# A change to a kernel

A Trainium2 kernel in raw Bass. Each change is traced through the code before it is run; then its result is given, and at the end why.

## The inputs

From the reference program:

~~~python
D_MODEL = 1024
BATCH = 1
SEQ = 256
DEPTH = 2
N_MIXERS = 2
N_ATTN_LAYERS = (DEPTH + 1) // 2
N_SGU_LAYERS = DEPTH // 2
N_HEADS = 16
N_KV_HEADS = 4
HEAD_DIM = 64
Q_PER_KV = N_HEADS // N_KV_HEADS
WINDOW = 128
BLOCK = 128
Q_DIM = N_HEADS * HEAD_DIM
KV_DIM = N_KV_HEADS * HEAD_DIM
QKV_DIM = Q_DIM + 2 * KV_DIM
ALIBI_MAX_BIAS = 8.0
CHUNK = 128
SGU_HALF = 3 * D_MODEL
N_SGU_GROUPS = 8
SGU_GROUP_DIM = SGU_HALF // N_SGU_GROUPS
D_FF = 2816
CONV_WIDTH = 3
EPS = 1e-6
DEPTH_2 = 1
D_SSM = D_MODEL
SSM_HEAD_DIM = 64
SSM_HEADS = D_SSM // SSM_HEAD_DIM
SSM_GROUPS = 2
SSM_STATE = 128
CONV_WIDTH_2 = 5
D_XBC = D_SSM + 2 * SSM_GROUPS * SSM_STATE
ATTN_HEAD_DIM = 64
ATTN_HEADS = D_MODEL // ATTN_HEAD_DIM
ATTN_KV_HEADS = 4
D_ATTN = ATTN_HEADS * ATTN_HEAD_DIM
D_KV = ATTN_KV_HEADS * ATTN_HEAD_DIM
D_MIX = D_SSM + D_ATTN
D_FF_2 = 4 * D_MODEL
IN_SIZES = (D_SSM, D_XBC, 2 * SSM_HEADS, D_ATTN, D_KV, D_KV)
D_IN = sum(IN_SIZES)
_drawn_inputs = setup_inputs
def setup_inputs(seed=0):
    out = dict(first_inputs(seed))
    for name, value in second_inputs(seed + 1).items():
        if name != "x":
            out[name + "_2"] = value
    return out
def setup_inputs(seed=0):
    import zlib
    import numpy as np
    out = dict(_drawn_inputs(seed))
    spreads = {}
    factors = {'sgu_ln_g': 3.365,
     'sgu_ln_b': 8.0,
     'ffn_conv_b': 3.192,
     'conv_b_2': 8.0,
     'd_skip_2': 5.5,
     'ssm_norm_2': 2.898,
     'attn_sink_2': 8.0,
     'norm_mlp_post_2': 3.059}
    for name, (base, spread) in spreads.items():
        noise = np.random.default_rng([zlib.crc32(name.encode()), seed]).standard_normal(out[name].shape)
        drawn = base * np.exp(spread * noise) if base else spread * noise
        out[name] = __import__('jax').numpy.asarray(drawn.astype(out[name].dtype))
    for name, factor in factors.items():
        out[name] = (out[name] * factor).astype(out[name].dtype)
    return out
~~~

## The kernel

This version passes the check below. Parts that the changes do not touch are left out, as marked.

~~~python
import math
from collections import namedtuple
import concourse.bass as bass
import numpy as np
from concourse import mybir
F32 = mybir.dt.float32
F32R = mybir.dt.float32r
ACT = mybir.ActivationFunctionType
ALU = mybir.AluOpType
AX = mybir.AxisListType
P = 128
SEQ = 256
TT = SEQ // P
D = 1024
KT = D // P
EPS = 1e-6
HEADS, KV_HEADS, DH = 16, 4, 64
REP = HEADS // KV_HEADS
QT = HEADS * DH // P
KVT = KV_HEADS * DH // P
QKT = QT + KVT
QK_ORDER = [t for g in range(KVT) for t in (QT + g, *range(REP * g, REP * g + REP))]
HEAD_AT = [REP * (2 * (t // REP) + half) + t % REP for t in range(QT) for half in range(2)]
SLOPE = [2.0 ** (-8.0 * (h + 1) / HEADS) for h in HEAD_AT]
FT = 2816 // P
SG = 3072
SGT = SG // P
SGC = SG // 512
GROUPS = 8
XT = 1536 // P
MT = 4096 // P
RING = 6
WARM_FIRST, WARM = 2, 4
HELD = 4
UNIT = 1024
# ... lines 36 to 38 left out
N_SGV = N_FFN0 + 3 * FT
N_SGU = N_SGV + 4 * SGC
N_SGO = N_SGU + SGT
N_FFN1 = N_SGO + SGT
N_MIX = N_FFN1 + 3 * FT
N_Z = N_MIX + XT + QT + KVT + 2
N_WO2 = N_Z + KT
N_MLP = N_WO2 + 2 * KT
UNITS = N_MLP + 2 * MT
# ... lines 48 to 54 left out
M_SINK1, M_SINK2, M_BV, M_DTB, M_ALOG, M_SKIP, M_BS, MISC = np.cumsum(
# ... lines 56 to 59 left out
def build(nc, w, x_in, cols_in, misc_in, tables_in, rows_in, ws_in, wdt_in, out):
# ... lines 61 to 64 left out
    def signals(prefix, names):
        return namedtuple(prefix, names)(*(sem(f"{prefix}_{name}") for name in names.split()))
# ... lines 67 to 73 left out
    misc = sb("misc", [P, MISC])
    tab = sb("tab", [P, TABLES])
    row = sb("row", [P, 2, D])
# ... lines 77 to 79 left out
    st = sb("st", [P, 96])
    pad = sb("pad", [P, 2, SEQ + 4])
    arena = sb("arena", [P, 16640])
    ps = nc.alloc_psum_tensor("ps", [P, 8, 512], F32)
# ... lines 84 to 92 left out
    ident, le, gt, ge, lt, one = (tab[:, o:o + P] for o in (T_ID, T_LE, T_GT, T_GE, T_LT, T_ONE))
    ybuf = cut(0, TT, D)
# ... lines 95 to 98 left out
    unit_used = sem("unit_used")
# ... lines 100 to 116 left out
    def hi_to(act, n):
        while act_at[0] <= min(n, UNITS - 1):
            hi_of(act, act_at[0])
            act_at[0] += 1
    def lo_to(dve, n):
        while dve_at[0] <= min(n, UNITS - 1):
            lo_of(dve, dve_at[0])
            dve_at[0] += 1
# ... lines 125 to 128 left out
    def features(pe, n, o, i=0, pre=None):
        s = n % RING
        pe.wait_ge(lo_done, n + 1 + RING * i)
        for k in range(KT):
            if pre is not None:
                pe.wait_ge(pre.lo, pre.base + k + 1)
            c = slice(k * P, (k + 1) * P)
            mm = three(pe, o, w_hi[:, s, c], w_lo[:, s, c], a_hi[:, k, :], a_lo[:, k, :],
                       k == 0, k == KT - 1)
        mm.then_inc(unit_used, 1)
    def tokens(pe, n, o, k0, nk, width, i=0, pre=None, tiles=range(TT)):
        s = n % RING
        pe.wait_ge(lo_done, n + 1 + RING * i)
        for k in range(nk):
            if pre is not None:
                pe.wait_ge(pre.lo, pre.base + k0 + k + 1)
            c = slice(k * width, (k + 1) * width)
            for tt in tiles:
                t = slice(tt * P, (tt + 1) * P)
                mm = three(pe, o[tt], a_hi[:, k0 + k, t], a_lo[:, k0 + k, t],
                           w_hi[:, s, c], w_lo[:, s, c], k0 + k == 0, k0 + k == KT - 1)
        if tiles[-1] == TT - 1:
            mm.then_inc(unit_used, 1)
    def accumulate(pe, n, slot, first, last, i=0, tiles=range(TT)):
        s = n % RING
        if tiles[0] == 0:
            pe.wait_ge(lo_done, n + 1 + RING * i)
        for tt in tiles:
# ... lines 157 to 160 left out
                    mm = pe.matmul(ps[:, 2 * tt + c, :], a[:, slot, t],
                                   b[:, s, c * 512:(c + 1) * 512], start=f, stop=z)
        if tiles[-1] == TT - 1:
            mm.then_inc(unit_used, 1)
# ... lines 165 to 171 stand in the diff
    ROW = cut(16384, SEQ)
    EPS_COL = st[:, 90:91]
    def turn_pe(pe, q, base=4):
        for k in range(KT):
            if k % 4 == 0:
                pe.wait_ge(q.scaled, 2 * TT * q.n + TT * (k // 4 + 1))
            for tt in range(TT):
                mm = pe.transpose(turned(k, base)[:, tt * P:(tt + 1) * P], ybuf[:, tt, k * P:(k + 1) * P], ident)
            if k % 2:
                mm.then_inc(q.turned, 1)
    def keep_warm(pe, products, bank, *after):
        pe.wait_ge(*after)
        for _ in range(products):
            pe.matmul(ps[:, bank, 0:P], ident, ident, start=True, stop=True)
    def norm_squares(act, q, view, done, c0):
        for tt in range(TT):
            act.wait_ge(*done(tt))
            if tt:
                act.wait_ge(q.sum, TT * q.n + tt)
            act.activation(junk[:, :], view(tt), ACT.Square,
                           accum_out=st[:, c0 + tt:c0 + tt + 1]).then_inc(q.sum, 1)
    def norm_root(act, q, c0):
        act.wait_ge(q.mean, q.n + 1)
        act.activation(st[:, c0 + 4:c0 + 6], st[:, c0 + 2:c0 + 4], ACT.Sqrt).then_inc(q.root, 1)
# ... lines 196 to 198 left out
    def norm_mean(dve, q, c0):
        dve.wait_ge(q.sum, TT * (q.n + 1))
        dve.tensor_scalar(st[:, c0 + 2:c0 + 4], st[:, c0:c0 + 2], 1.0 / D, EPS,
                          ALU.mult, ALU.add).then_inc(q.mean, 1)
# ... lines 203 to 209 left out
    def scale_dve(dve, q, c0, src):
        for h in range(2):
            c = slice(h * D // 2, (h + 1) * D // 2)
            for tt in range(TT):
                dve.tensor_scalar(ybuf[:, tt, c], src[:, tt, c], st[:, c0 + 6 + tt:c0 + 7 + tt], None,
                                  ALU.mult).then_inc(q.scaled, 1)
    def turned(k, base=4):
# ... lines 217 to 219 left out
    def halves_act(act, q, g, base=4, tiles=range(KT)):
        for k in tiles:
            act.wait_ge(q.turned, KT // 2 * q.n + k // 2 + 1)
            act.activation(a_hi[:, k, :], turned(k, base), ACT.Copy, scale=gain(g, k)).then_inc(q.hi, 1)
    def halves_dve(dve, q, g, base=4):
        for k in range(KT):
            dve.wait_ge(q.hi, KT * q.n + k // 2 * 2 + 2)
            dve.scalar_tensor_tensor(a_lo[:, k, :], turned(k, base), gain(g, k),
                                     a_hi[:, k, :].bitcast(F32), ALU.mult,
                                     ALU.subtract).then_inc(q.lo, 1)
    def update(n, n_last):
        return Update(n, n_last, *post_sems, next_sems)
    acc = [ps[:, 2 * tt:2 * tt + 2, :].rearrange("p a b -> p (a b)") for tt in range(TT)]
    def acc_ready(eng, u, tt):
        if tt:
            eng.wait_ge(unit_used, u.n_last + 1)
        else:
            eng.wait_ge(u.tile0, u.n + 1)
    def after(u):
        return Pre(u.next.lo, 2 * KT * u.n + KT)
    def tile(tt):
        return slice(tt * P, (tt + 1) * P)
    def held_pe(pe, u, held, ready, first, turn_early):
        for n, slot in held:
            ready(slot)
            mm = accumulate(pe, n, slot, first and n == held[0][0], n == u.n_last, tiles=(0,))
        mm.then_inc(u.tile0, 1)
# ... lines 247 to 253 stand in the diff
        bank, c = (6, 7, 1, 2)[k // 2] if tt else 4 + k // 4, k % 2 if tt else k % 4
# ... lines 255 to 268 stand in the diff
            mm = pe.matmul(ps[:, bank, tile(tt)], st[:, 14 + tt:15 + tt].to_broadcast([P, P]), ident,
                           start=True, stop=True)
        mm.then_inc(u.next.row, 1)
    def row_dve(dve, rows, bank):
        dve.wait_ge(next_sems.row, rows)
        dve.tensor_copy(ROW, ps[:, bank, 0:SEQ]).then_inc(next_sems.row_out, 1)
        dve.wait_ge(next_sems.row_out, rows)
    def post_act(act, u, tt, bias):
        if bias:
            act.wait_ge(u.biased, tt + 1)
        else:
            acc_ready(act, u, tt)
        act.activation(junk[:, :], ybuf[:, tt, :] if bias else acc[tt], ACT.Square,
                       accum_out=st[:, tt:tt + 1]).then_inc(u.sum, 1)
        act.wait_ge(u.sum, TT * u.n + tt + 1)
        act.activation(st[:, 4 + tt:5 + tt], st[:, tt:tt + 1], ACT.Sqrt, bias=EPS_COL,
                       scale=1.0 / D).then_inc(u.root, 1)
    def next_act(act, u, tt):
        act.wait_ge(u.added, 4 * u.n + 2 * tt + 2)
        act.activation(junk[:, :], x[:, tt, :], ACT.Square,
                       accum_out=st[:, 8 + tt:9 + tt]).then_inc(u.next.sum, 1)
        act.wait_ge(u.next.sum, TT * u.n + tt + 1)
        act.activation(st[:, 12 + tt:13 + tt], st[:, 8 + tt:9 + tt], ACT.Sqrt, bias=EPS_COL,
                       scale=1.0 / D).then_inc(u.next.root, 1)
    def hi_tile_act(act, u, tt, g, tiles=range(KT)):
        for k in tiles:
            act.wait_ge(u.next.turned, KT * (TT * u.n + tt) + spun_with(tt, k))
            act.activation(a_hi[:, k, tile(tt)], spun(tt, k), ACT.Copy,
                           scale=gain(g, k)).then_inc(u.next.hi, 1)
    def lo_tile_dve(dve, u, tt, g):
        for k in range(KT):
            dve.wait_ge(u.next.hi, KT * (TT * u.n + tt) + spun_with(tt, k))
            dve.scalar_tensor_tensor(a_lo[:, k, tile(tt)], spun(tt, k), gain(g, k),
                                     a_hi[:, k, tile(tt)].bitcast(F32), ALU.mult,
                                     ALU.subtract).then_inc(u.next.lo, 1)
    def add_dve(dve, u, tt, r, bias):
        acc_ready(dve, u, tt)
        if tt == 0:
            dve.wait_ge(row_loaded[r % 2], 16 * (r // 2 + 1))
        if bias is not None:
            if tt == 0:
                dve.wait_ge(row_loaded[bias % 2], 16 * (bias // 2 + 1))
            dve.tensor_tensor(ybuf[:, tt, :], acc[tt], row[:, bias % 2, :], ALU.add).then_inc(u.biased, 1)
            dve.wait_ge(u.biased, tt + 1)
            term = cut(3072 + tt * D, D)
            for h in range(2):
                dve.tensor_tensor(term[:, half(h)], ybuf[:, tt, half(h)], row[:, r % 2, half(h)],
                                  ALU.mult).then_inc(u.term, 1)
            dve.wait_ge(u.term, 2 * tt + 2)
            dve.wait_ge(u.root, tt + 1)
            dve.reciprocal(st[:, 6 + tt:7 + tt], st[:, 4 + tt:5 + tt]).then_inc(u.inv, 1)
            dve.wait_ge(u.inv, tt + 1)
            for h in range(2):
                dve.scalar_tensor_tensor(x[:, tt, half(h)], term[:, half(h)], st[:, 6 + tt:7 + tt],
                                         x[:, tt, half(h)], ALU.mult, ALU.add).then_inc(u.added, 1)
            return
        dve.wait_ge(u.sum, TT * u.n + tt + 1)
        for h in range(2):
            dve.tensor_tensor(ybuf[:, tt, half(h)], acc[tt][:, half(h)], row[:, r % 2, half(h)],
                              ALU.mult).then_inc(u.term, 1)
            if h == 0:
                dve.wait_ge(u.root, TT * u.n + tt + 1)
                dve.reciprocal(st[:, 6 + tt:7 + tt], st[:, 4 + tt:5 + tt]).then_inc(u.inv, 1)
                dve.wait_ge(u.inv, TT * u.n + tt + 1)
            dve.wait_ge(u.term, 4 * u.n + 2 * tt + h + 1)
            dve.scalar_tensor_tensor(x[:, tt, half(h)], ybuf[:, tt, half(h)], st[:, 6 + tt:7 + tt],
                                     x[:, tt, half(h)], ALU.mult, ALU.add).then_inc(u.added, 1)
    def half(h):
        return slice(h * D // 2, (h + 1) * D // 2)
# ... lines 338 to 350 stand in the diff
        next_act(act, u, 0)
        if bias:
            post_act(act, u, 1, bias)
            hi_tile_act(act, u, 0, g)
        else:
            hi_tile_act(act, u, 0, g)
            post_act(act, u, 1, bias)
        hi_tile_act(act, u, 1, g)
        hi_to(act, u.n_last + 4)
        next_act(act, u, 1)
        act.preload_act_table(following)
        hi_to(act, u.n_last + RING)
    def update_dve(dve, u, g, r, bias=None):
        add_dve(dve, u, 0, r, bias)
        if bias is None:
            lo_tile_dve(dve, u, 0, g)
            add_dve(dve, u, 1, r, bias)
        else:
            add_dve(dve, u, 1, r, bias)
            lo_tile_dve(dve, u, 0, g)
        next_inverse(dve, u, 0)
# ... lines 372 to 396 stand in the diff
        for tt in range(TT):
            post_act(act, u, tt, False)
    def last_update_dve(dve, u, r):
        for tt in range(TT):
            add_dve(dve, u, tt, r, None)
# ... lines 402 to 418 left out
    def ffn_pe(pe, f, n0, u, following, turn_early=True):
        for n in range(2):
            features(pe, n0 + n, ps[:, 3 * n, 0:SEQ], pre=after(u))
        row_pe(pe, u, 1)
        ffn_in_pe(pe, f, n0, 1)
        ffn_in_pe(pe, f, n0, 2)
        pe.wait_ge(next_sems.row_out, f_row[f])
        pe.wait_ge(f.lo, 1)
        accumulate(pe, f_out(n0, 0), f_slot(0), True, False)
        ffn_in_pe(pe, f, n0, 3)
        pe.wait_ge(f.lo, 2)
        accumulate(pe, f_out(n0, 1), f_slot(1), False, False)
        with pe.Fori(0, (FT - 6) // 2) as i:
            for t in (4, 5):
                ffn_in_pe(pe, f, n0, t, i)
                pe.wait_ge(f.lo, t - 1 + 2 * i)
                accumulate(pe, f_out(n0, t - 2), f_slot(t), False, False, i)
        ffn_in_pe(pe, f, n0, FT - 2)
        ffn_in_pe(pe, f, n0, FT - 1)
        held = [(f_out(n0, t), f_slot(t)) for t in range(FT - HELD, FT)]
        held_pe(pe, following, held, lambda slot: pe.wait_ge(f.lo, FT - HELD + [s for _, s in held].index(slot) + 1),
                False, turn_early)
# ... lines 441 to 510 left out
    A_Q, A_K, A_V = cut(3072, QT, SEQ), cut(5120, KVT, SEQ), cut(5632, TT, KV_HEADS * DH)
    def qk_bank(j):
        return 4 + j % 4 if j else 0
    def qk1_pe(pe, j, pre=None):
# ... lines 515 to 521 left out
    def qk1_dve(dve, j):
        dve.wait_ge(unit_used, N_QKV1 + j + 1)
        is_k, g = j % (1 + REP) == 0, j // (1 + REP)
        dst = A_K[:, g, :] if is_k else A_Q[:, j - 1 - g, :]
# ... lines 526 to 529 left out
        for tt in range(TT):
# ... lines 531 to 610 left out
    def attn_normalise(eng, q, first, g, b, done):
        seen, at, width = attn_plan(first)
        s = A_S[:, g % 3, :, at[b]:at[b] + P * len(seen[b])]
        inv = stq[:, g % 2, 6, b * REP:(b + 1) * REP].rearrange("p (r a) -> p r a", a=1)
# ... lines 615 to 619 left out
    def attn_dve(dve, q, first, m_sink):
        seen, at, width = attn_plan(first)
        dist = tab[:, T_D1:T_D1 + width] if first else tab[:, T_D2:T_D2 + width]
        def maxima(g):
# ... lines 624 to 641 left out
            two = lambda k: stat(k).rearrange("p (b r) -> p b r", b=TT)
# ... lines 643 to 740 left out
    G_V, G_U = cut(0, TT, SG), cut(TT * SG, SGT, SEQ)
# ... lines 742 to 744 left out
    L_SUM, L_SQ, L_TOT, L_NEG, L_VSUM, L_VAR, L_ROOT, L_INV, L_SHIFT = 0, 12, 24, 26, 28, 30, 32, 34, 36
    g_sem = signals("sgu", "v u u_scaled masked rows rows_out stat square root vn mixed affine gated product hi lo")
# ... lines 747 to 754 left out
    def sgu_spatial(pe, j, i=0):
# ... lines 756 to 760 left out
            rhs = G_WS[:, g, :] if isinstance(i, int) else \
                G_WS[:, bass.ds(g + 2 * i, 1), :].rearrange("p a t -> p (a t)")
            mm = pe.matmul(ps[:, 4 + j % 3, c * P:(c + 1) * P], G_VN[:, j % 3, c, :], rhs,
                           start=True, stop=True)
# ... lines 765 to 771 stand in the diff
        pe.wait_ge(g_sem.masked, 1)
        for h in range(2):
            mm = pe.matmul(ps[:, 6 + h, :], one, G_WS[:, 4 * h:4 * h + 4, :], start=True, stop=True)
# ... lines 775 to 777 left out
        row_pe(pe, u, 6)
# ... lines 779 to 792 left out
        pe.wait_ge(next_sems.row_out, 2)
# ... lines 794 to 798 left out
        def out_tile(j, i=0):
            pe.wait_ge(g_sem.lo, j + 1 + 6 * i)
# ... lines 801 to 817 left out
    def sgu_act(act):
# ... lines 819 to 841 left out
        def pair(p, i, split):
            split(0)
            act.wait_ge(g_sem.u_scaled, p + 1 + 3 * i)
            dst = G_U[:, 2 * p:2 * p + 2, :] if isinstance(i, int) else G_U[:, bass.ds(2 * p + 6 * i, 2), :]
# ... lines 846 to 848 left out
        def vn(j, i=0):
            if j >= 3:
                act.wait_ge(g_sem.mixed, j - 2 + 6 * i)
            for tt in range(TT):
                src = G_V[:, tt, j * P:(j + 1) * P] if isinstance(i, int) else \
                    G_V[:, tt, bass.ds(j * P + 6 * P * i, P)]
                act.activation(G_VN[:, j % 3, tt, :], src, ACT.Identity,
                               bias=lns[:, L_SHIFT + tt:L_SHIFT + tt + 1],
                               scale=lns[:, L_INV + tt:L_INV + tt + 1]).then_inc(g_sem.vn, 1)
# ... lines 858 to 977 left out
    def sgu_pool(pool):
        def affine(j):
# ... lines 980 to 985 left out
            pool.tensor_tensor(G_AFF[:, b, :], G_AFF[:, b, :], misc[:, M_BS + g * P:M_BS + (g + 1) * P],
                               ALU.add).then_inc(g_sem.affine, 1)
# ... lines 988 to 991 left out
    S_X, S_B, S_F = cut(6144, TT, D), cut(8192, TT, 256), cut(8704, 4, SEQ)
    S_T, S_XDD, S_ST = cut(9728, 2, 512), cut(10752, 512), cut(11264, 2, 512)
    S_E, S_LA, S_CB = cut(12288, 4, 512), cut(14336, 2, 512), cut(15360, 2, 2, P)
    S_CV, S_SL = cut(12288, 2, SEQ), cut(12800, 2, SEQ)
    S_Z = cut(12288, TT, D)
    x_sem = signals("xbc", "copied conv silu turned moved")
# ... lines 998 to 1007 stand in the diff
                pe.wait_ge(x_sem.moved, j - 1)
            for tt in range(TT):
# ... lines 1010 to 1019 stand in the diff
                turn(j - 1)
# ... lines 1021 to 1033 stand in the diff
            dst = S_X[:, :, j * P:(j + 1) * P] if j < 8 else S_B[:, :, (j - 8) * P:(j - 7) * P]
            act.activation(dst, ps[:, 6 + j % 2, 0:SEQ].rearrange("p (a b) -> p a b", a=TT),
# ... lines 1036 to 1045 stand in the diff
            if j == DT_STEP:
                dt_act(act)
            if j == DT_SUMS + 1:
                decay_act(act)
            act.wait_ge(x_sem.conv, 5 * j + 5)
# ... lines 1051 to 1061 stand in the diff
            dve.tensor_scalar(S_CV[:, b, :], pad[:, b, 0:SEQ], cols[:, c:c + 1], cols[:, c + 5:c + 6],
                              ALU.mult, ALU.add).then_inc(x_sem.conv, 1)
            for k in range(1, 5):
                dve.wait_ge(x_sem.conv, 5 * j + k)
                dve.scalar_tensor_tensor(S_CV[:, b, :], pad[:, b, k:k + SEQ], cols[:, c + k:c + k + 1],
                                         S_CV[:, b, :], ALU.mult, ALU.add).then_inc(x_sem.conv, 1)
            lo_to(dve, x_unit(j) + 6)
            if j == DT_STEP:
                dt_dve(dve)
# ... lines 1071 to 1080 stand in the diff
    d_sem = signals("dt", "w_hi w_lo product step exp ln sums decay")
    V_A, V_NEG, V_E, V_U, V_L, V_D, V_EQ, V_D2, V_RD, V_T, V_DT, V_DA = range(12)
    def dt_pe(pe):
        pe.wait_ge(d_sem.w_lo, 1)
        for tt in range(TT):
            t = slice(tt * P, (tt + 1) * P)
            for k in range(KT):
                mm = three(pe, ps[:, 1, 32 * tt:32 * tt + 32], a_hi[:, k, t], a_lo[:, k, t],
# ... lines 1089 to 1105 stand in the diff
        act.activation(ex[:, :, :].rearrange("p a b -> p (a b)"), ps[:, 1, 128:192], ACT.Exp).then_inc(d_sem.decay, 1)
    def dt_dve(dve):
        v = lambda k: dts[:, k, :]
        two = lambda k: v(k).rearrange("p (a b) -> p a b", a=TT)
        row32 = lambda t, o: t[:, o:o + 32].rearrange("p (a b) -> p a b", a=1).to_broadcast([P, TT, 32])
        step = [0]
        def then(ins):
            ins.then_inc(d_sem.step, 1)
# ... lines 1114 to 1120 stand in the diff
        then(dve.tensor_scalar(v(V_D), v(V_U), 1.0, None, ALU.subtract))
        then(dve.tensor_scalar(v(V_EQ), v(V_U), 1.0, None, ALU.is_equal))
        then(dve.tensor_tensor(v(V_D2), v(V_D), v(V_EQ), ALU.add))
        then(dve.reciprocal(v(V_RD), v(V_D2)))
        then(dve.tensor_tensor(v(V_T), v(V_E), v(V_RD), ALU.mult))
        dve.wait_ge(d_sem.ln, 1)
        then(dve.tensor_tensor(v(V_D), v(V_L), v(V_EQ), ALU.add))
# ... lines 1128 to 1130 left out
    s_sem = signals("ssd", "la diff exp m pair cb cb_out decayed xdd state state_out off scaled skipped t y comb")
# ... lines 1132 to 1134 left out
    def eight(v):
        return v.rearrange("p (h e) -> p h e", h=8)
    def y_of(n):
        return ybuf[:, n % 2, (n // 2) * 512:(n // 2 + 1) * 512]
# ... lines 1139 to 1145 stand in the diff
            if b >= 2:
                pool.wait_ge(s_sem.diff, b - 1)
            o = 32 * c + 16 * d + 8 * g + 4 * q
            mask = (gt, lt)[d].rearrange("p (a b) -> p a b", a=1).to_broadcast([P, 4, P])
            pool.tensor_tensor(S_LA[:, b % 2, :].rearrange("p (h t) -> p h t", h=4), mask,
                               heads_bc(dts[:, V_DA, o:o + 4], 4, P), ALU.mult).then_inc(s_sem.la, 1)
            if b % 2 and 3 <= b <= 9:
                n = (b - 3) // 2
                pool.wait_ge(x_sem.moved, XT - 2)
# ... lines 1155 to 1157 left out
    def ssd_pe(pe):
# ... lines 1159 to 1191 left out
        def off(k):
            g, c = k // 2, k % 2
            pe.wait_ge(s_sem.state_out, k + 1)
            if g:
                pe.wait_ge(s_sem.scaled, 2 - c)
            pe.matmul(ps[:, 2 + (1 - c), :], S_F[:, 2 + g, (1 - c) * P:(2 - c) * P], S_ST[:, c, :],
                      start=True, stop=True).then_inc(s_sem.off, 1)
        pe.wait_ge(at2.v, TT)
        for k in range(4):
            products(k)
            diff(4 * k)
            diff(4 * k + 1)
            state(k)
            diff(4 * k + 2)
            if k:
# ... lines 1207 to 1211 left out
    def ssd_act(act):
        act.wait_ge(x_sem.silu, XT)
        for k in range(4):
            g = k // 2
            for b in range(4 * k, 4 * k + 4):
# ... lines 1217 to 1220 left out
                if b % 4 == 1:
# ... lines 1222 to 1224 left out
                    act.activation(S_ST[:, k % 2, :], ps[:, 7, :], ACT.Copy).then_inc(s_sem.state_out, 1)
            if k % 2:
                for n in (2 * g, 2 * g + 1):
# ... lines 1228 to 1230 left out
                    for h in range(8):
                        o = slice(h * DH, (h + 1) * DH)
                        ins = act.activation(S_T[:, n % 2, o], ps[:, 2 + n % 2, o], ACT.Copy,
                                             scale=ex[:, 2 + n % 2, 8 * g + h:8 * g + h + 1])
                    ins.then_inc(s_sem.scaled, 1)
    def ssd_dve(dve):
# ... lines 1237 to 1246 left out
        for k in range(4):
# ... lines 1248 to 1264 left out
            for q in range(2):
                for d in range(2):
                    b = 4 * k + 2 * q + d
                    dve.wait_ge(s_sem.exp, b + 1)
                    for h in range(4):
                        e = S_E[:, b % 4, h * P:(h + 1) * P]
                        t = 32 * c + 16 * d + 8 * g + 4 * q + h
                        ins = dve.scalar_tensor_tensor(e, e, dts[:, V_DT, t:t + 1], S_CB[:, k % 2, d, :],
# ... lines 1273 to 1275 left out
                dve.tensor_tensor(S_E[:, 2 * q, :], S_E[:, 2 * q, :], S_E[:, 2 * q + 1, :],
                                  ALU.add).then_inc(s_sem.pair, 1)
# ... lines 1278 to 1280 left out
    z_sem = signals("z", "silu gated")
    def z_pe(pe, c, k):
        tokens(pe, N_Z + 4 * c + k, [ps[:, 4 + 2 * c, :], ps[:, 5 + 2 * c, :]], 2 * k, 2, 512)
    def z_act(act, c):
# ... lines 1285 to 1291 stand in the diff
            dve.tensor_tensor(ybuf[:, tt, :], ybuf[:, tt, :], S_Z[:, tt, :], ALU.mult).then_inc(z_sem.gated, 1)
    def wo2(pe, k):
        if k >= KT:
            pe.wait_ge(at2.lo, (k - KT) // 2 + 1)
# ... lines 1296 to 1298 left out
    def attn2_pe(pe):
# ... lines 1300 to 1303 left out
        pe.wait_ge(at2.qk, QKT)
# ... lines 1305 to 1312 left out
        pe.wait_ge(z_sem.silu, 2)
# ... lines 1314 to 1316 left out
        for h in range(0, HEADS, 2):
            if h == MIX_TURN - 1:
                pe.wait_ge(at2.biased, HEADS)
                turn_pe(pe, mix, 0)
            if h == 8:
                pe.wait_ge(mix.lo, KT * (mix.n + 1))
# ... lines 1323 to 1395 left out
    m_sem = signals("mlp", "scaled square hi lo")
# ... lines 1397 to 1404 left out
    def mlp_pe(pe, u, following):
        def up(t, i=0, pre=None):
            if t >= 4:
                pe.wait_ge(m_sem.scaled, t - 2 + 3 * i)
            features(pe, m_up(t), ps[:, m_bank(t, i), 0:SEQ], i, pre)
        def down(t, i=0):
            pe.wait_ge(m_sem.lo, t + 1 + 3 * i)
            accumulate(pe, m_down(t), m_slot(t), t == 0, False, i)
        up(0, pre=after(u))
# ... lines 1414 to 1420 stand in the diff
                up(t, i)
                down(t - 2, i)
        up(MT - 2)
        up(MT - 1)
        held = [(m_down(t), m_slot(t)) for t in range(MT - HELD, MT)]
        held_pe(pe, following, held,
                lambda slot: pe.wait_ge(m_sem.lo, MT - HELD + [s for _, s in held].index(slot) + 1), False, False)
    def mlp_act(act):
        def step(t, i, split):
            split(0)
            act.wait_ge(m_sem.square, t + 1 + 3 * i)
            if 3 <= t < MT - 1:
                act.wait_ge(unit_used, m_down(t - 3) + 1 + RING * i)
            act.activation(a_hi[:, m_slot(t), :], M_PR[:, t % 3, :], ACT.Copy).then_inc(m_sem.hi, 1)
            split(1)
        mlp_steps(act, step, hi_of, hi_to, act_at)
    def mlp_dve(dve):
        def step(t, i, split):
            dve.wait_ge(unit_used, m_up(t) + 1 + RING * i)
            dve.tensor_tensor(M_RL[:, t % 3, :], ps[:, m_bank(t, i), 0:SEQ], ROW, ALU.mult).then_inc(m_sem.scaled, 1)
            dve.wait_ge(m_sem.scaled, t + 1 + 3 * i)
            dve.scalar_tensor_tensor(M_PR[:, t % 3, :], M_RL[:, t % 3, :], 0.0, M_RL[:, t % 3, :],
                                     ALU.max, ALU.mult).then_inc(m_sem.square, 1)
            split(0)
            dve.wait_ge(m_sem.hi, t + 1 + 3 * i)
# ... lines 1446 to 1452 stand in the diff
        for t in range(2):
            step(t, 0, lambda j, t=t: half_to(eng, N_MLP + 6 + t))
        step(2, 0, lambda j: half_to(eng, m_up(2) + 6 + j))
        with eng.Fori(0, (MT - 5) // 3) as i:
            for t in (3, 4, 5):
                step(t, i, lambda j, t=t: half_of(eng, m_up(t) + 6 + j, i))
# ... lines 1459 to 1462 left out
    updates = [update(n, begins - 1) for n, begins in enumerate((N_FFN0, N_SGV, N_FFN1, N_MIX, N_MLP, UNITS))]
    ffn = [ffn_sems("ffn0"), ffn_sems("ffn1")]
    f_row = {ffn[0]: 1, ffn[1]: 3}
    at1, at2 = attn_sems("attn1"), attn_sems("attn2")
    x_rows, out_rows = (v.rearrange("(t p) d -> p t d", p=P) for v in (x_in, out))
    with nc.Block() as block:
        @block.sync
        def _(sp):
# ... lines 1471 to 1474 left out
            with sp.Fori(0, UNITS // RING - 1) as i:
                for s in range(RING):
                    sp.wait_ge(lo_done, s + 1 + RING * i)
                    sp.dma_start(raw[:, s, :], w[bass.ds(i * RING + RING + s, 1)].rearrange("a p n -> p (a n)")
                                 ).then_inc(raw_loaded[s], 16)
            for n in range(2 * TT):
                sp.wait_ge(post_sems.added, 4 * 5 + n + 1)
                sp.dma_start(out_rows[:, n // 2, half(n % 2)], x[:, n // 2, half(n % 2)]).then_inc(out_done, 16)
# ... lines 1483 to 1521 left out
        def _(act):
            act.dma_start(ident, tables_in[:, T_ID:T_ID + P]).then_inc(ident_loaded, 16)
# ... lines 1524 to 1530 left out
            act.dma_start(misc[:, 0:M_BS], misc_in[:, 0:M_BS].to_broadcast([P, M_BS])).then_inc(early_loaded, 16)
# ... lines 1532 to 1534 left out
            act.activation(wdt_hi[:], wdt[:], ACT.Copy).then_inc(d_sem.w_hi, 1)
            hi_to(act, N_FFN0 + 1)
            act.wait_ge(pad_ready, 2)
            update_act(act, updates[0], 1, True, ACT.Gelu_apprx_tanh)
            ffn_act(act, ffn[0], N_FFN0)
            update_act(act, updates[1], 2, False, ACT.Gelu_apprx_tanh)
# ... lines 1541 to 1547 stand in the diff
            attn2_act(act)
            hi_to(act, N_MLP + 1)
            update_act(act, updates[4], 5, False, ACT.Copy)
            mlp_act(act)
            last_update_act(act, updates[5])
        @block.vector
        def _(dve):
# ... lines 1555 to 1560 left out
            dve.wait_ge(d_sem.w_hi, 1)
            dve.tensor_tensor(wdt_lo[:], wdt[:], wdt_hi[:].bitcast(F32), ALU.subtract).then_inc(d_sem.w_lo, 1)
            lo_to(dve, N_FFN0 + 1)
            update_dve(dve, updates[0], 1, 1, 0)
            dve.wait_ge(pad_ready, 2)
            ffn_dve(dve, ffn[0], N_FFN0, 0)
            update_dve(dve, updates[1], 2, 2)
# ... lines 1568 to 1575 stand in the diff
            lo_to(dve, N_MLP + 1)
            update_dve(dve, updates[4], 5, 5)
            mlp_dve(dve)
            last_update_dve(dve, updates[5], 6)
        @block.tensor
        def _(pe):
            keep_warm(pe, WARM_FIRST, 7, ident_loaded, 16)
            for tt in range(TT):
                keep_warm(pe, WARM_FIRST, 7, first.sum, tt + 1)
            turn_pe(pe, first)
            attn1_pe(pe)
            def settle(u, *tiles):
# ... lines 1588 to 1605 stand in the diff
            mlp_pe(pe, updates[4], updates[5])
def head_order():
    return np.concatenate([np.arange(h * DH, (h + 1) * DH) for h in HEAD_AT])
def as_features(m):
    k, n = m.shape
    return m.reshape(KT, P, n // P, P).transpose(2, 1, 0, 3).reshape(n // P, P, KT * P)
def as_tokens(m, width):
    k, n = m.shape
    nk = UNIT // width
    v = m.reshape(KT // nk, nk, P, n // width, width).transpose(3, 0, 2, 1, 4)
    return v.reshape(-1, P, UNIT)
def as_rows(m):
    return m.reshape(-1, P, D)
def interleave(groups):
    return np.stack(groups, 1).reshape(-1, P, UNIT)
# ... lines 1621 to 1626 left out
def qkv_units(q, k, v):
    return np.concatenate([as_features(q[:, head_order()]), as_features(k), as_tokens(v, 256)])
def tiles(v):
# ... lines 1630 to 1634 left out
    before = np.where(f > p, p + P - f, FAR)
# ... lines 1636 to 1651 left out
def layouts(v):
    order = head_order()
    qkv, win2 = v["attn_w_qkv"][0], v["w_in_2"][0]
    z, xbc, dt, q2, k2, v2 = np.split(win2, np.cumsum([D, XT * P, 32, QT * P, 256]), 1)
    wout2 = v["w_out_2"][0]
    up, down = as_features(v["w_up_2"][0]), as_rows(v["w_down_2"][0])
    w = np.concatenate([
        qkv_units(qkv[:, :D], qkv[:, D:D + 256], qkv[:, D + 256:])[QK_ORDER + [QKT, QKT + 1]],
        as_rows(v["attn_w_o"][0][order]),
        ffn_units(v["ffn_w_in"][0], v["ffn_w_out"][0]),
        as_tokens(v["sgu_w_in"][0][:, SG:], 512),
# ... lines 1663 to 1669 stand in the diff
    ])
    bq = v["attn_b_qkv"][0]
    gains = [v["norm_mix_pre"][0], v["norm_ffn_pre"][0], v["norm_mix_pre"][1], v["norm_ffn_pre"][1],
             v["norm_mix_pre_2"][0], v["norm_mlp_pre_2"][0], v["ssm_norm_2"][0]]
    conv = np.concatenate([v["ffn_conv_w"], v["ffn_conv_b"][:, None]], 1)
    conv = conv.reshape(2, 4, FT, P).transpose(3, 0, 2, 1).reshape(P, -1)
    xc = np.concatenate([v["conv_w_2"][0], v["conv_b_2"]], 0).reshape(6, XT, P).transpose(2, 1, 0).reshape(P, -1)
# ... lines 1677 to 1679 left out
    misc = np.concatenate([v["attn_sinks"][0][HEAD_AT], v["attn_sink_2"][0][HEAD_AT], bq[D + 256:], v["dt_bias_2"].ravel(),
# ... lines 1681 to 1687 left out
~~~

## The check

Each version is built for the chip and then run in the instruction-level simulator with its race detector on. The run must end, and the outputs must be finite and agree with the reference within bounds. A version can fail by a data race, a semaphore race, a deadlock, NaN or inf, wrong values, a read of memory that it has not written, or a refusal by the build. The simulator fills memory that was never written with NaN and refuses most reads of bytes that still belong to an earlier tile.

## Change 1, to the kernel above

~~~diff
--- before.py
+++ after.py
@@ -165,7 +165,7 @@
         return mm
     pre_sems = signals("pre", "sum mean root inv scaled turned hi lo")
     post_sems = signals("post", "tile0 biased term sum root inv added")
-    next_sems = signals("next", "sum root inv scaled turned hi lo row row_out")
+    next_sems = signals("next", "sum root inv turned hi lo row row_out")
     Norm = namedtuple("Norm", "n sum mean root inv scaled turned hi lo")
     Pre = namedtuple("Pre", "lo base")
     Update = namedtuple("Update", "n n_last tile0 biased term sum root inv added next")
@@ -247,7 +247,7 @@
         for n, slot in held[:-1]:
             accumulate(pe, n, slot, first and n == held[0][0], False, tiles=(1,))
         if turn_early:
-            turn_tile_pe(pe, u, 0, x)
+            turn_tile_pe(pe, u, 0)
         n, slot = held[-1]
         accumulate(pe, n, slot, False, True, tiles=(1,))
     def spun(tt, k):
@@ -255,14 +255,11 @@
         return ps[:, bank, c * P:(c + 1) * P]
     def spun_with(tt, k):
         return k // 2 * 2 + 2 if tt else k // 4 * 4 + 4
-    def turn_tile_pe(pe, u, tt, src):
+    def turn_tile_pe(pe, u, tt):
         for k in range(KT):
             if k % 4 == 0:
-                if src is x:
-                    pe.wait_ge(u.added, 4 * u.n + 2 * tt + k // 4 + 1)
-                else:
-                    pe.wait_ge(u.next.scaled, 2 * tt + k // 4 + 1)
-            pe.transpose(spun(tt, k), src[:, tt, k * P:(k + 1) * P], ident).then_inc(u.next.turned, 1)
+                pe.wait_ge(u.added, 4 * u.n + 2 * tt + k // 4 + 1)
+            pe.transpose(spun(tt, k), x[:, tt, k * P:(k + 1) * P], ident).then_inc(u.next.turned, 1)
     def row_pe(pe, u, bank):
         for tt in range(TT):
             pe.wait_ge(u.next.inv, TT * u.n + tt + 1)
@@ -338,13 +335,6 @@
     def next_inverse(dve, u, tt):
         dve.wait_ge(u.next.root, TT * u.n + tt + 1)
         dve.reciprocal(st[:, 14 + tt:15 + tt], st[:, 12 + tt:13 + tt]).then_inc(u.next.inv, 1)
-    def scale_tile_dve(dve, u, tt):
-        next_inverse(dve, u, tt)
-        dve.wait_ge(u.next.inv, TT * u.n + tt + 1)
-        dve.wait_ge(u.added, 4 * u.n + 2 * tt + 2)
-        for h in range(2):
-            dve.tensor_scalar(ybuf[:, tt, half(h)], x[:, tt, half(h)], st[:, 14 + tt:15 + tt], None,
-                              ALU.mult).then_inc(u.next.scaled, 1)
     def update_act(act, u, g, bias, following):
         act.preload_act_table(ACT.Sqrt)
         post_act(act, u, 0, bias)
@@ -372,25 +362,6 @@
         lo_tile_dve(dve, u, 1, g)
         lo_to(dve, u.n_last + 4)
         next_inverse(dve, u, 1)
-        lo_to(dve, u.n_last + RING)
-    def scaled_update_act(act, u, g, following):
-        act.preload_act_table(ACT.Sqrt)
-        post_act(act, u, 0, False)
-        next_act(act, u, 0)
-        post_act(act, u, 1, False)
-        hi_tile_act(act, u, 0, g, range(4))
-        next_act(act, u, 1)
-        act.preload_act_table(following)
-        hi_tile_act(act, u, 0, g, range(4, KT))
-        hi_tile_act(act, u, 1, g)
-        hi_to(act, u.n_last + RING)
-    def scaled_update_dve(dve, u, g, r):
-        add_dve(dve, u, 0, r, None)
-        scale_tile_dve(dve, u, 0)
-        add_dve(dve, u, 1, r, None)
-        scale_tile_dve(dve, u, 1)
-        lo_tile_dve(dve, u, 0, g)
-        lo_tile_dve(dve, u, 1, g)
         lo_to(dve, u.n_last + RING)
     def last_update_act(act, u):
         act.preload_act_table(ACT.Sqrt)
@@ -765,7 +736,7 @@
         mm.then_inc(g_sem.mixed, 1)
     def sgu_pe(pe, u):
         sgu_v_pe(pe, 0, range(2), Pre(u.next.lo, 2 * KT * u.n), (0,))
-        turn_tile_pe(pe, u, 1, x)
+        turn_tile_pe(pe, u, 1)
         sgu_v_pe(pe, 0, range(2), after(u), (1,))
         sgu_v_pe(pe, 0, range(2, 4), after(u))
         sgu_v_pe(pe, 1)
@@ -998,10 +969,11 @@
     def xbc_dst(j):
         return S_SL[:, j % 2, :] if j < 8 else S_F[:, j - 8, :]
     def x_unit(j):
-        return N_MIX + 2 * j
+        return N_MIX + 2 + (2 * j if j < QKT else j + QKT)
     def x_bank(j):
-        return 4 + j % 2 if j else 0
-    def mixer_in_pe(pe, pre, q):
+        return 4 + j % 2
+    V_BANKS = (0, 3)
+    def mixer_in_pe(pe, u, q):
         def turn(j):
             pe.wait_ge(x_sem.silu, j + 1)
             if j >= 2:
@@ -1010,10 +982,17 @@
                 mm = pe.transpose(ps[:, 6 + j % 2, tt * P:(tt + 1) * P],
                                   xbc_dst(j)[:, tt * P:(tt + 1) * P], ident)
             mm.then_inc(x_sem.turned, 1)
+        def v(tt, pre):
+            for h in range(2):
+                tokens(pe, N_MIX + h, [ps[:, b, 0:256] for b in V_BANKS], 4 * h, 4, 256, pre=pre, tiles=(tt,))
+        v(0, Pre(u.next.lo, 2 * KT * u.n))
+        turn_tile_pe(pe, u, 1)
+        v(1, after(u))
+        row_pe(pe, u, 2)
         for j in range(XT):
             if j >= 2:
                 pe.wait_ge(x_sem.copied, j - 1)
-            features(pe, x_unit(j), ps[:, x_bank(j), 0:SEQ], pre=None if j else pre)
+            features(pe, x_unit(j), ps[:, x_bank(j), 0:SEQ])
             if j == 0:
                 dt_pe(pe)
             if 1 <= j < XT - 1:
@@ -1021,13 +1000,13 @@
             if j == DT_SUMS:
                 dt_sums_pe(pe)
             if j < QKT:
-                if j >= 2:
+                if j == 0:
+                    pe.wait_ge(next_sems.row_out, 4)
+                elif j == 1:
+                    pe.wait_ge(q.v, TT)
+                else:
                     pe.wait_ge(q.qk, j - 1)
                 features(pe, x_unit(j) + 1, ps[:, 2 + j % 2, 0:SEQ])
-            else:
-                if j == QKT:
-                    pe.wait_ge(d_sem.decay, 1)
-                tokens(pe, x_unit(j) + 1, [ps[:, 0, 0:256], ps[:, 1, 0:256]], 4 * (j - QKT), 4, 256)
     def mixer_in_act(act):
         def move(j):
             act.wait_ge(x_sem.turned, j + 1)
@@ -1036,10 +1015,6 @@
                            ACT.Copy).then_inc(x_sem.moved, 1)
         for j in range(XT):
             hi_to(act, x_unit(j) + 5)
-            act.wait_ge(unit_used, x_unit(j) + 1)
-            if j >= 2:
-                act.wait_ge(x_sem.conv, 5 * (j - 1))
-            act.activation(pad[:, j % 2, 2:2 + SEQ], ps[:, x_bank(j), 0:SEQ], ACT.Copy).then_inc(x_sem.copied, 1)
             if 2 <= j < XT:
                 move(j - 2)
             hi_to(act, x_unit(j) + 6)
@@ -1051,11 +1026,18 @@
             if 2 <= j < 8:
                 act.wait_ge(x_sem.turned, j - 1)
             act.activation(xbc_dst(j), S_CV[:, j % 2, :], ACT.Silu).then_inc(x_sem.silu, 1)
-    def mixer_in_dve(dve, q):
+    def mixer_in_dve(dve, q, u):
+        row_dve(dve, 4, 2)
+        for tt in range(TT):
+            dve.wait_ge(unit_used, N_MIX + 2)
+            dve.tensor_scalar(A_V[:, tt, :], ps[:, V_BANKS[tt], 0:256], st[:, 14 + tt:15 + tt], None,
+                              ALU.mult).then_inc(q.v, 1)
         for j in range(XT):
             lo_to(dve, x_unit(j) + 5)
             c = C_XBC + 6 * j
             b = j % 2
+            dve.wait_ge(unit_used, x_unit(j) + 1)
+            dve.tensor_tensor(pad[:, b, 2:2 + SEQ], ps[:, x_bank(j), 0:SEQ], ROW, ALU.mult).then_inc(x_sem.copied, 1)
             dve.wait_ge(x_sem.copied, j + 1)
             if j >= 2:
                 dve.wait_ge(x_sem.silu, j - 1)
@@ -1071,10 +1053,8 @@
             if j < QKT:
                 dve.wait_ge(unit_used, x_unit(j) + 2)
                 dst = A_Q[:, j, :] if j < QT else A_K[:, j - QT, :]
-                dve.tensor_scalar(dst, ps[:, 2 + j % 2, 0:SEQ], DH ** -0.5 if j < QT else 1.0, None,
-                                  ALU.mult).then_inc(q.qk, 1)
-        dve.wait_ge(unit_used, N_Z)
-        dve.tensor_copy(A_V[:, :, :], ps[:, 0:2, 0:256]).then_inc(q.v, TT)
+                dve.scalar_tensor_tensor(dst, ps[:, 2 + j % 2, 0:SEQ], DH ** -0.5 if j < QT else 1.0, ROW,
+                                         ALU.mult, ALU.mult).then_inc(q.qk, 1)
     dts = sb("dts", [P, 12, 64])
     ex = sb("ex", [P, 4, HEADS])
     ea = sb("ea", [P, 32])
@@ -1089,17 +1069,17 @@
                            wdt_hi[:, k, :], wdt_lo[:, k, :], k == 0, k == KT - 1)
         mm.then_inc(d_sem.product, 1)
     def dt_sums_pe(pe):
-        pe.wait_ge(d_sem.step, 12)
+        pe.wait_ge(d_sem.step, 13)
         da = dts[:, V_DA, :].rearrange("p (a b) -> p a b", a=TT)
         for n, (m, c, d) in enumerate(((gt, 0, 0), (lt, 1, 1), (ge, 0, 1), (le, 1, 0))):
             mm = pe.matmul(ps[:, 1, 128 + 16 * n:144 + 16 * n], m, da[:, c, 16 * d:16 * d + 16],
                            start=True, stop=True)
         mm.then_inc(d_sem.sums, 1)
     def dt_act(act):
-        act.wait_ge(d_sem.step, 2)
+        act.wait_ge(d_sem.step, 3)
         act.activation(dts[:, V_E, :], dts[:, V_NEG, :], ACT.Exp).then_inc(d_sem.exp, 1)
         act.activation(ea[:, :], misc[:, M_ALOG:M_ALOG + 32], ACT.Exp).then_inc(d_sem.exp, 1)
-        act.wait_ge(d_sem.step, 3)
+        act.wait_ge(d_sem.step, 4)
         act.activation(dts[:, V_L, :], dts[:, V_U, :], ACT.Ln).then_inc(d_sem.ln, 1)
     def decay_act(act):
         act.wait_ge(d_sem.sums, 1)
@@ -1114,7 +1094,9 @@
             step[0] += 1
             dve.wait_ge(d_sem.step, step[0])
         dve.wait_ge(d_sem.product, 1)
-        then(dve.tensor_tensor(two(V_A), ps[:, 1, 0:64].rearrange("p (a b) -> p a b", a=TT), row32(misc, M_DTB), ALU.add))
+        for tt in range(TT):
+            then(dve.scalar_tensor_tensor(two(V_A)[:, tt, :], ps[:, 1, 32 * tt:32 * tt + 32], st[:, 14 + tt:15 + tt],
+                                          misc[:, M_DTB:M_DTB + 32], ALU.mult, ALU.add))
         then(dve.scalar_tensor_tensor(v(V_NEG), v(V_A), -1.0, v(V_A), ALU.mult, ALU.min))
         dve.wait_ge(d_sem.exp, 2)
         then(dve.tensor_scalar(v(V_U), v(V_E), 1.0, None, ALU.add))
@@ -1139,7 +1121,7 @@
     def x_of(n):
         return S_X[:, n % 2, (n // 2) * 512:(n // 2 + 1) * 512]
     def ssd_pool(pool):
-        pool.wait_ge(d_sem.step, 12)
+        pool.wait_ge(d_sem.step, 13)
         for b in range(16):
             k, q, d = b // 4, b // 2 % 2, b % 2
             g, c = k // 2, k % 2
@@ -1285,7 +1267,7 @@
         for tt in range(TT):
             act.wait_ge(unit_used, N_Z + 4 * c + 4)
             act.activation(S_Z[:, tt, c * 512:(c + 1) * 512], ps[:, 4 + 2 * c + tt, :],
-                           ACT.Silu).then_inc(z_sem.silu, 1)
+                           ACT.Silu, scale=st[:, 14 + tt:15 + tt]).then_inc(z_sem.silu, 1)
     def z_dve(dve):
         dve.wait_ge(z_sem.silu, 4)
         for tt in range(TT):
@@ -1414,7 +1396,7 @@
         row_pe(pe, u, 1)
         up(1)
         up(2)
-        pe.wait_ge(next_sems.row_out, 4)
+        pe.wait_ge(next_sems.row_out, 5)
         down(0)
         with pe.Fori(0, (MT - 5) // 3) as i:
             for t in (3, 4, 5):
@@ -1446,7 +1428,7 @@
             dve.tensor_tensor(a_lo[:, m_slot(t), :], M_PR[:, t % 3, :], a_hi[:, m_slot(t), :].bitcast(F32),
                               ALU.subtract).then_inc(m_sem.lo, 1)
             split(1)
-        row_dve(dve, 4, 1)
+        row_dve(dve, 5, 1)
         mlp_steps(dve, step, lo_of, lo_to, dve_at)
     def mlp_steps(eng, step, half_of, half_to, at):
         half_to(eng, N_MLP + 5)
@@ -1541,7 +1523,7 @@
             sgu_act(act)
             update_act(act, updates[2], 3, False, ACT.Gelu_apprx_tanh)
             ffn_act(act, ffn[1], N_FFN1)
-            scaled_update_act(act, updates[3], 4, ACT.Silu)
+            update_act(act, updates[3], 4, False, ACT.Silu)
             mixer_in_act(act)
             hi_to(act, N_Z + 5)
             ssd_act(act)
@@ -1568,8 +1550,8 @@
             sgu_dve(dve)
             update_dve(dve, updates[2], 3, 3)
             ffn_dve(dve, ffn[1], N_FFN1, 1)
-            scaled_update_dve(dve, updates[3], 4, 4)
-            mixer_in_dve(dve, at2)
+            update_dve(dve, updates[3], 4, 4)
+            mixer_in_dve(dve, at2, updates[3])
             lo_to(dve, N_Z + 5)
             ssd_dve(dve)
             attn2_dve(dve)
@@ -1588,18 +1570,13 @@
                 keep_warm(pe, WARM, 0, u.sum, TT * u.n + 2)
                 keep_warm(pe, WARM, 0, u.inv, TT * u.n + 2)
                 for tt in tiles:
-                    turn_tile_pe(pe, u, tt, x)
+                    turn_tile_pe(pe, u, tt)
             settle(updates[0], 0, 1)
             ffn_pe(pe, ffn[0], N_FFN0, updates[0], updates[1])
             sgu_pe(pe, updates[1])
             settle(updates[2], 1)
-            ffn_pe(pe, ffn[1], N_FFN1, updates[2], updates[3], False)
-            keep_warm(pe, WARM, 0, updates[3].sum, TT * 3 + 2)
-            turn_tile_pe(pe, updates[3], 0, ybuf)
-            keep_warm(pe, WARM, 0, updates[3].added, 4 * 3 + 4)
-            keep_warm(pe, WARM, 0, updates[3].next.sum, TT * 3 + 2)
-            turn_tile_pe(pe, updates[3], 1, ybuf)
-            mixer_in_pe(pe, after(updates[3]), at2)
+            ffn_pe(pe, ffn[1], N_FFN1, updates[2], updates[3])
+            mixer_in_pe(pe, updates[3], at2)
             ssd_pe(pe)
             attn2_pe(pe)
             settle(updates[4], 1)
@@ -1663,7 +1640,9 @@
         as_features(v["sgu_w_in"][0][:, :SG]),
         as_rows(v["sgu_w_out"][0]),
         ffn_units(v["ffn_w_in"][1], v["ffn_w_out"][1]),
-        np.stack([as_features(xbc), qkv_units(q2, k2, v2)], 1).reshape(-1, P, UNIT),
+        as_tokens(v2, 256),
+        interleave([as_features(xbc)[:QKT], qkv_units(q2, k2, v2)[:QKT]]),
+        as_features(xbc)[QKT:],
         as_tokens(z, 512),
         as_rows(np.concatenate([wout2[:D], wout2[D:][order]])),
         lagged([up], down),
~~~

### Trace

1. The diff, hunk by hunk.
 - `next_sems` loses `scaled`; `turn_tile_pe` loses `src`, always waits `u.added` and reads `x`.
 - `scale_tile_dve`, `scaled_update_act` and `scaled_update_dve` go; update 3 uses `update_act`/`update_dve`.
 - `x_unit`, `x_bank` and `V_BANKS` change: banks 4/5 for xBC, 0 and 3 for V.
 - `mixer_in_pe` computes V first, turns tile 1, then issues `row_pe(pe, u, 2)`. The qk waits change, and the V tail with its `d_sem.decay` wait goes.
 - The `pad` copy moves from ACT to DVE and multiplies by `ROW`; V, qk, dt and z take the inverse root.
 - `d_sem.step` thresholds rise by one; `row_out` for the MLP goes 4 to 5.
 - `ffn_pe` for layer 1 uses the early turn; the weight order is rearranged.

2. Early turn and banks at the FFN end. `held_pe` runs `turn_tile_pe(pe, u, 0)`, writing `spun(0,k)` into banks 4 and 5 after `u.added` >= 13 and 14 (4*3+1, +2). The FFN's own use of 4/5 is over, since the held slots waited for `f.lo` up to FT. DVE reaches `added` 14 from `add_dve(0)`, needing `u.tile0` >= 4, `row_loaded[0]` >= 48 and ACT's tile 0 statistics. The last accumulate writes banks 2 and 3 while ACT and DVE are on 0, 1, 4 and 5. `hi_tile_act` tile 0 writes token columns 0 to 127 while that accumulate reads tile 1 columns. No shared bytes.

3. Can `v(0)` deadlock? It waits `lo_done` >= N_MIX+1 and N_MIX+2 before PE turns tile 1, while `update_dve` calls `lo_to(u.n_last + 4)` only after tile 1. The splits must therefore come from the end of `ffn_act`/`ffn_dve`, which are left out. `sgu_pe` has the same demand after the same functions: units N_SGV and N_SGV+1, with tile 1 turned afterwards. Relative to the FFN's n0 these are the same indices, n0+3*FT and one more. The requirement is met by the same code. Their ring slots need units N_MIX-6 and N_MIX-5 used, both before the four held units.

4. V accumulation. `v(0)`: h=0 covers k0=0, h=1 covers k0=4, in bank 0; waits are `next.lo` >= 48+1 to 48+8. Tile 0 increments nothing, because `tiles[-1]` is 0. The turn of tile 1 writes banks 6, 7, then 1, 2 after `added` 15 and 16; by 16 both `acc` tiles are read. `v(1)` waits lo 57 to 64 and writes bank 3, then raises `unit_used` to N_MIX+1 and N_MIX+2. Each bank has one group, started at k=0 and stopped at k=7, with no other start in it between. The Trainium skill's PSUM page says a start clears the bits of its whole bank, and bank 0 and bank 3 each hold a single open group.

5. Row. `row_pe(u, 2)` overwrites bank 2, which held `spun(1,6)` and `spun(1,7)`. `v(1)` has waited lo 64, so both readers have finished. It waits `inv` >= 7 and 8; `next_inverse(1)` follows `lo_to(N_MIX+3)`, needing only unit N_MIX-3 used. Row count: FFN0 1, SGU 2, FFN1 3, mixer 4, MLP 5, matching the waits 4 and 5. `row_dve(dve, 4, 2)` waits `row_out` before `ROW` is read. PE's qk j=0 reuses bank 2 after `row_out` 4; qk j=1 reuses bank 3 after `q.v` 2, and DVE increments `q.v` twice by 1, which also meets `at2.v` >= TT.

6. Is `ROW` intact through j=11? It is arena 16384 to 16640, and the printed mixer cuts end at 15872 (`S_CB`). `A_V` is 5632 to 6144, between `A_K` and `S_X`, so the earlier V write survives the mixer's printed cuts. Other cuts are unprinted.

7. Units. N_Z-N_MIX = 12+8+2+2 = 24. V takes 0 and 1, ten pairs take 2 to 21, xBC 10 and 11 take 22 and 23. `x_unit(0)`=2, `x_unit(9)`=20, `x_unit(10)`=22, `x_unit(11)`=23. The packing gives `as_tokens(v2, 256)` 2 units, the interleave 20, and `[QKT:]` 2. The orders agree.

8. Ring progress. j=0: `x_unit+5` is unit 7, reusing the slot of unit 1, used by `v(1)`; `+6` is unit 8, needing unit 2, features j=0. j=5: unit 17 needs unit 11, qk j=4, which waits `q.qk` >= 3. j=10: unit 27 needs unit 21, qk j=9. j=11: unit 29 needs unit 23, the last features. No wait points forward.

9. `pad` on DVE. Copy j waits `unit_used` `x_unit(j)+1`, and the following `x_sem.copied` >= j+1 closes the read after write. Is overwriting `pad[j%2]` safe against conv j-2? The reader is on the same engine, and conv j-1's waits `5 * j + k`, at its own j, already passed 5(j-1). Thus the removed ACT wait is covered. PE's reuse of bank 4 at j=2 waits `copied` >= 1. Banks 4 and 5 were freed by the tile 0 lo reads. ACT's loss of its `unit_used` wait is harmless: its next reads wait `conv` or `turned`.

10. dt. Steps: A 1 and 2, NEG 3, U 4, D 5, EQ 6, D2 7, RD 8, T 9, D 10, three unprinted lines to 13. ACT's 3 and 4 match NEG and U. `ps[:, 1, 32*tt:...]` has tokens on partitions, so the `[P,1]` scalar `st[:, 14+tt]` is the right shape, with one PSUM tensor operand. Bank 1 then holds only dt and its sums; the sums wait step 13. Does removing PE's `decay` wait let PE hit bank 1 too early? `decay_act` precedes later Silus on ACT, whose queue the Trainium skill's PSUM page calls strict FIFO. PE's later `turn` waits for those before `ssd_pe`.

11. Values. `a_hi`/`a_lo` now carry gain times x without the root. xBC takes `ROW` before the convolution, q and k take `ROW`, V and dt take the token scalar, and z takes `scale=` inside Silu before the nonlinearity. All consumers of the projection are covered. Is `st[:, 14:16]` still live at z? The mixer norm's statistics offset is unprinted, but that norm reads the gated output, after both `z_silu` pairs; attention uses `stq`. ACT's read is ordered after the DVE reciprocal through PE's `inv` wait and `unit_used`.

12. Names. All printed callers of `turn_tile_pe` drop the argument; `u.next.scaled` has no printed user left; `norm` objects take `pre_sems`. `following` = Silu, as before.

13. No fault follows from the printed lines. The riskiest new access is DVE rewriting `pad` without ACT's old wait, closed by DVE's own conv waits and `x_sem.copied`. Next is `v(0)` ahead of the tile 1 turn, closed by the identical demand in `sgu_pe`. Forecast: the version runs to the end with matching values, with a small residue for left-out lines.

Verdict before the run: it passes the check (chance of passing: 86 in 100).

### Result

The version failed with a data race.

~~~text
PsumBankConflict: PSUM bank conflict (core 0): PE WRITE(ps) and the earlier Activation READ(ps) both use PSUM bank 6, partitions 0-31, and nothing orders them: the earlier instruction is Activation instruction #641 and engine PE is only synchronized with Activation instructions through #639.
Prior Instruction I-1657 : ACT Activation wait:S[xbc_turned]>=9 out=[dt.float32@arena_set+8192:[[16640, 128], [256, 2], [1, 128]]] in=[dt.float32@ps_set+3072:[[4096, 128], [1, 256]], 0, 1, 0] func=ActivationFunctionType.Copy  update:S[xbc_moved]++1
Current Instruction I-7959 :  PE Matmult wait:S[attn2_v]>=2 out=[dt.float32@ps_set+3072:[[4096, 128], [1, 128]]] in=[dt.float32@arena_set+9216:[[16640, 128], [1, 128]], dt.float32@arena_set+8704:[[16640, 128], [1, 128]]] start_tensor_calc=True stop_tensor_calc=True tile_size=(128, 128) tile_position=(0, 0)  update:S[ssd_cb]++1
~~~

## Trying a fix

PE's first `ssd_pe` product writes bank 6 after only `at2.v` >= 2; Activation #641, `move(8)` (turned >= 9), reads that bank, and PE knows ACT through #639. PE's last ACT waits are in `turn(9)`: silu 10, moved 8, which cover `move(7)`. ACT runs `move(8)` at j=10. Formerly DVE raised `q.v` after the mixer loop, past `copied` 12, an ACT increment that followed `move(8)` and the tenth step's Silu. The change puts `q.v` before the loop. The same product reads `S_F[:, 2]`, which Silu j=10 writes, and bank 7 and banks 4 and 5 have late readers too. A wait at the entry of `ssd_pe` for `x_sem.silu` >= XT covers both moves, all of `S_F` and, through conv 60, DVE's copies; `moved` alone would not.

~~~diff
--- before.py
+++ after.py
@@ -1179,5 +1179,5 @@
             pe.matmul(ps[:, 2 + (1 - c), :], S_F[:, 2 + g, (1 - c) * P:(2 - c) * P], S_ST[:, c, :],
                       start=True, stop=True).then_inc(s_sem.off, 1)
-        pe.wait_ge(at2.v, TT)
+        pe.wait_ge(x_sem.silu, XT)
         for k in range(4):
             products(k)
~~~

Silu 12 follows `move(9)` and `decay_act` on ACT and waits for conv 60, which follows the last `copied` and every qk read on DVE. All of these need only PE work issued before `ssd_pe`, so no wait points forward. The V wait dropped here already stands at j=1 in `mixer_in_pe`. The remaining risk is a left-out line of `ssd_dve` or the pool that leaned on ACT's old `copied`, or a value fault so far hidden. Chance of passing: 84 in 100.

The patched version passed the check.

The run confirms that one wait at the entry of `ssd_pe` orders the reported pair; the patched version was not run on a chip. It cures the fault and adds more order than that first product needs: it now waits for Silu j=11, whose `S_F[:, 3]` it does not read. Change 1 stays whole. No run tested bank 7 or banks 4 and 5 alone.

## Why change 1 failed

A wait orders only what came before the increments that it counts, so `pe.wait_ge(at2.v, TT)` kept its name and value but lost its meaning when `q.v` moved ahead of the loop. Before the change, DVE's earlier wait on ACT's last `pad` copy had carried ACT's reads up to `move(8)` over to PE; `move(9)` came after that copy.

The rule comes from the message: the same bank and partitions, with nothing ordering them. The Trainium skill's PSUM page says a TensorE write overlapping a ScalarE read there raises `PSUM_COLLISION` and can return wrong data. A run on a chip would go wrong in that way if the two overlap in time; this was not run.

The trace in hindsight. Step 5 is where it went wrong. It saw that the early `q.v` "also meets `at2.v` >= TT" and took the satisfied count for a closed check. It did not ask what the wait had ordered when `q.v` came last. Step 9 called ACT's loss of its `unit_used` wait harmless after checking ACT's own reads, which holds for those reads, but the removed ACT copy was also a link from ACT through DVE to PE.

No step took the last trips of `move` and of the Silu against what PE does next. Those lines are printed, as is `pe.wait_ge(at2.v, TT)` ahead of `products(k)`. Step 13 ranked the `pad` rewrite riskiest and so missed the handover to `ssd_pe`. Its forecast of a pass was wrong. The lost order can be read from the printed lines, but the body of `products` is left out, and only the message shows that it writes bank 6. A handover into left-out code should have stood among the risks.

To carry over. When a change moves a semaphore's increment earlier or moves a copy to another engine, list every later wait on that semaphore or on the copy's, and ask what each still orders, directly or through another engine. Check it against the last trips of every engine that reads or writes the memory used after that wait.
